# A change to a kernel

A Trainium2 kernel in raw Bass. Each change is traced through the code before it is run; then its result is given, and at the end why.

## The inputs

From the reference program:

~~~python
D_MODEL = 1024
BATCH = 1
SEQ = 512
DEPTH = 1
N_HEADS = 8
HEAD_DIM = 64
ATTN_WIDTH = N_HEADS * HEAD_DIM
MOBA_BLOCK = 256
MOBA_TOPK = 3
Q_CHUNK = 128
POOL_WINDOWS = (2, 4, 8, 16)
N_POOL_GROUPS = len(POOL_WINDOWS)
POOL_WIDTH = D_MODEL // 2
POOL_GROUP_IN = POOL_WIDTH // N_POOL_GROUPS
POOL_GROUP_OUT = D_MODEL // N_POOL_GROUPS
N_BRANCHES = 2
IN_PROJ_WIDTH = 3 * ATTN_WIDTH + POOL_WIDTH + N_BRANCHES * D_MODEL
N_EXPERT_GROUPS = 4
EXPERTS_PER_GROUP = 8
N_EXPERTS = N_EXPERT_GROUPS * EXPERTS_PER_GROUP
TOP_K_INNER = 2
EXPERT_HIDDEN = 256
N_ADA = 6
EPS = 1e-6
kernel_name = "hybrid_moba_pool_hiermoe_adaln"
_drawn_inputs = setup_inputs
def setup_inputs(seed: int = 0) -> dict:
    key = jax.random.key(seed)
    ks = jax.random.split(key, 24)
    f32 = jnp.float32
    L, D = DEPTH, D_MODEL
    def nrm(k, shape, s):
        return jax.random.normal(k, shape, f32) * s
    return {
        "x": nrm(ks[0], (BATCH, SEQ, D), 1.0),
        "c": nrm(ks[1], (BATCH, D), 1.0),
        "w_ada": nrm(ks[2], (L, D, N_ADA * D), 0.5 * D ** -0.5),
        "b_ada": nrm(ks[3], (L, N_ADA * D), 0.01),
        "norm1": 1.0 + nrm(ks[4], (L, D), 0.05),
        "w_in": nrm(ks[5], (L, D, IN_PROJ_WIDTH), D ** -0.5),
        "q_norm": 1.0 + nrm(ks[6], (L, HEAD_DIM), 0.05),
        "k_norm": 1.0 + nrm(ks[7], (L, HEAD_DIM), 0.05),
        "w_attn_up": nrm(ks[8], (L, ATTN_WIDTH, D), ATTN_WIDTH ** -0.5),
        "w_pool": nrm(ks[9], (L, N_POOL_GROUPS, POOL_GROUP_IN, POOL_GROUP_OUT), POOL_GROUP_IN ** -0.5),
        "pool_scale": 1.0 + nrm(ks[10], (L, D), 0.1),
        "w_out": nrm(ks[11], (L, D, D), D ** -0.5),
        "norm2": 1.0 + nrm(ks[12], (L, D), 0.05),
        "w_router_g": nrm(ks[13], (L, D, N_EXPERT_GROUPS), D ** -0.5),
        "b_router_g": nrm(ks[14], (L, N_EXPERT_GROUPS), 0.01),
        "w_router_e": nrm(ks[15], (L, D, N_EXPERTS), D ** -0.5),
        "b_router_e": nrm(ks[16], (L, N_EXPERTS), 0.01),
        "w1": nrm(ks[17], (L, N_EXPERT_GROUPS, EXPERTS_PER_GROUP, D, EXPERT_HIDDEN), D ** -0.5),
        "w3": nrm(ks[18], (L, N_EXPERT_GROUPS, EXPERTS_PER_GROUP, D, EXPERT_HIDDEN), D ** -0.5),
        "w2": nrm(ks[19], (L, N_EXPERT_GROUPS, EXPERTS_PER_GROUP, EXPERT_HIDDEN, D), EXPERT_HIDDEN ** -0.5),
    }
def setup_inputs(seed=0):
    import zlib
    import numpy as np
    out = dict(_drawn_inputs(seed))
    spreads = {}
    factors = {'b_ada': 4.5,
     'norm1': 5.324,
     'q_norm': 8.0,
     'k_norm': 8.0,
     'pool_scale': 3.319,
     'norm2': 3.939,
     'b_router_g': 8.0,
     'b_router_e': 8.0}
    for name, (base, spread) in spreads.items():
        noise = np.random.default_rng([zlib.crc32(name.encode()), seed]).standard_normal(out[name].shape)
        drawn = base * np.exp(spread * noise) if base else spread * noise
        out[name] = __import__('jax').numpy.asarray(drawn.astype(out[name].dtype))
    for name, factor in factors.items():
        out[name] = (out[name] * factor).astype(out[name].dtype)
    return out
~~~

## The kernel

This version passes the check below. Parts that the changes do not touch are left out, as marked.

~~~python
from contextlib import ExitStack
import concourse.bass as bass
from concourse import mybir
F32 = mybir.dt.float32
F32R = mybir.dt.float32r
BF16 = mybir.dt.bfloat16
I32 = mybir.dt.int32
ALU = mybir.AluOpType
ACT = mybir.ActivationFunctionType
AX = mybir.AxisListType
P = 128
T, D = 512, 1024
TT, KT = T // P, D // P
HEADS, HD = 8, 64
AW = HEADS * HD
HP = AW // P
PW = D // 2
WINDOWS = (2, 4, 8, 16)
NG, EPG = 4, 8
E = NG * EPG
F = 256
FT = F // P
SLOTS = 64
PAIRS = E // 2
MAXB = 2 * T // SLOTS
EPS = 1e-6
NEG = -1e30
# ... lines 28 to 33 stand in the diff
def hybrid_trunk(nc, x, c, w_ada, b_ada, norm1, w_in, q_norm, k_norm, w_attn_up, w_pool, pool_scale, w_out,
                 norm2, w_router_g, b_router_g, w_router_e, b_router_e, w1, w3, w2, out):
    x_v = x.rearrange("b (t p) d -> (b t) p d", p=P)
    out_v = out.rearrange("b (t p) d -> (b t) p d", p=P)
    ada_v = w_ada.rearrange("l (p k) n -> (l p) k n", k=KT)
    bada_v = b_ada.rearrange("l (j p k) -> (l p) j k", k=KT, p=P)
    win_v = w_in.rearrange("l (k p) n -> (l p) k n", p=P)
    wup_v = w_attn_up.rearrange("l (k p) n -> (l p) k n", p=P)
    wout_v = w_out.rearrange("l (k p) n -> (l p) k n", p=P)
    w1_v = w1.rearrange("l g e (p k) f -> (l g e) p (k f)", k=KT)
    w3_v = w3.rearrange("l g e (p k) f -> (l g e) p (k f)", k=KT)
    w2_v = w2.rearrange("l g e (p k) n -> (l g e) p (k n)", k=FT)
    xn2_d = nc.dram_tensor("xn2_scratch", (T, D), F32).ap()
    mod_d = nc.dram_tensor("mod_scratch", (2, D), F32).ap()
    y_d = nc.dram_tensor("y_scratch", (2 * T, D), F32).ap()
    y2_d = nc.dram_tensor("y_overflow", (2 * T, D), F32).ap()
    ctx = ExitStack()
    with ctx:
        def sb(name, shape, dt=F32):
            return ctx.enter_context(nc.sbuf_tensor(name, shape, dt))
        def sem(name):
            return ctx.enter_context(nc.semaphore(name))
        bank = ctx.enter_context(nc.psum_tensor("bank", [P, 8, CH], F32))
        xs = sb("xs", [P, TT, D])
# ... lines 58 to 60 left out
        late = sb("late", [P, 2 * 6144])
# ... lines 62 to 65 left out
        ROUTE = 3 * TT * E + 4 * E + 2 * TT
# ... lines 67 to 76 left out
        wr = sb("wr", [P, KT, NG + E])
        br = sb("br", [1, NG + E])
# ... lines 79 to 91 left out
        gidx = sb("gidx", [P, PAIRS], I32)
        sidx = sb("sidx", [P, PAIRS], I32)
        slotv = sb("slotv", [P, PAIRS, 4])
# ... lines 95 to 131 left out
        AR = arena[:, :]
        OU = late[:, 0:8192]
        MG = late[:, 8192:12288]
        mergedT = MG.rearrange("p (k t) -> p k t", k=KT)
        slot = [carve(AR, 0, 4096), OU[:, 0:4096], OU[:, 4096:8192], carve(AR, 4096, 4096),
                carve(AR, 18432, 4096)]
        qT = carve(AR, 8192, HP, T)
        kT = carve(AR, 10240, HP, T)
        vt = carve(AR, 12288, TT, AW)
        pT = carve(AR, 14336, 4, T)
        attnT = carve(AR, 16384, HP, T)
        sg = carve(AR, 18432, KT, T)
        qn = carve(AR, 22528, 2, AW)
        PT = carve(AR, 22528, 2, 2, TT, P)
        pw = sg[:, 2:4, :].rearrange("p a (b n) -> p (a b) n", b=2)
        ptmp = [sg[:, 4, :], sg[:, 5, :]]
        zeros = sg[:, 6, :]
        rows = [acc[:, v, 0:CH] for v in range(2)]
        sqbuf = probs[:, 0, 0, :]
        xn = MG.rearrange("p (t d) -> p t d", t=TT)
        xn2 = hT[:, :, :].rearrange("p a b -> p (a b)").rearrange("p (t d) -> p t d", t=TT)
        h2T = probs[:, :, :, :].rearrange("p a b c -> p (a b c)").rearrange("p (u k t) -> p u k t", u=2, k=KT)
# ... lines 154 to 159 stand in the diff
        xg = [HT[:, 0:D], HT[:, D:2 * D]]
        xgT = [carve(HT, 3072, KT, P), carve(HT, 2048, KT, P)]
        xg_of = lambda q: PR[:, D:2 * D] if q == 1 else xg[q % 2]
        xgT_of = lambda q: carve(PR, 0, KT, P) if q == 0 else xgT[q % 2]
        place0 = carve(g1b[:, :], 0, TT, 2, SLOTS)
        place = []
        for qs, starts in zip(IDX_GROUPS, ([g1b[:, 512 + 128 * t:] for t in range(TT)],
                                           [HT[:, 128 * t:] for t in range(TT)],
                                           [acc[:, 1, :], HT[:, 3072:], g1b[:, :], PR[:, 0:]])):
            e_ = 2 * len(qs)
            place.append([b[:, 0:e_ * SLOTS // 2].bitcast(BF16).rearrange("p (e s) -> p e s", e=e_) for b in starts])
        c32 = carve(PR, 1024, KT, 32)
        vecs = PR[0:32, 1280:1280 + P]
        halves = xv[:, 6:8]
        mod_rows = route[:, 0:CH]
        mod_cols = cols[:, 10:12, :]
        absb = carve(PR, 0, 2, CH)
        hs = [carve(g1b[:, :], 768, F), carve(g1b[:, :], 512, F)]
        hidT = carve(g1b[:, :], 0, 2, FT, P)
        th = carve(g1b[:, :], 0, 2, FT, SLOTS)
        sl = carve(g1b[:, :], 256, 2, FT, SLOTS)
        hid = carve(g1b[:, :], 512, 2, FT, SLOTS)
        iota_s = iotas[:, 0:SLOTS]
        iota_e = iotas[:, 64:64 + E]
        iota_g = iotas[:, 96:96 + NG]
        iota_b = iotas[:, 100:100 + MAXB]
        ring = [AR[:, 6144 * s:6144 * (s + 1)] for s in range(4)] + [late[:, 0:6144], late[:, 6144:12288]]
# ... lines 187 to 190 left out
        yg = carve(AR, 12288, TT, 2, D)
        yHL = nc.alloc_sbuf_tensor_at("y_parts", [P, LAST, 2, D], F32R, offset=arena_at + 4 * 20480)
        spreadT = nc.alloc_sbuf_tensor_at("slot_to_token", [P, LAST, TT, P], F32R, offset=hT_at + 4 * 1024)
# ... lines 194 to 212 left out
        em, eq1, maskf, rm = (work(TT, E) for _ in range(4))
        maskm = work(TT * E // 2).bitcast(BF16).rearrange("p (t e) -> p t e", t=TT)
        sums = work(TT * PAIRS * 2).bitcast(BF16).rearrange("p (t q c) -> p t q c", t=TT, q=PAIRS)
        tokg = work(PAIRS)
        work = worker(route[:, :], ROUTE)
        oh1, oh2, rk = (work(TT, E) for _ in range(3))
        cnt = work(E)
        nx = [work(E) for _ in range(3)]
        xsum = st[:, 0:2 * MAXB].rearrange("p (h b) -> p h b", h=2)
        posf = work(2, TT)
        xcmp = carve(wr[:, :, :].rearrange("p k n -> p (k n)"), 0, E // 2, MAXB)
        xem = wr[:, :, :].rearrange("p k n -> p (k n)")[:, 0:TT * E].rearrange("p (t e) -> p t e", t=TT)
# ... lines 225 to 317 left out
        w13_loaded = [sem(f"w13_loaded{i}") for i in range(RING)]
# ... lines 319 to 332 left out
        y_done = sem("y_done")
        y_drained = sem("y_drained")
        y_stored = [sem(f"y_stored{i}") for i in range(3)]
        yg_loaded = [sem(f"yg_loaded{i}") for i in range(TT)]
# ... lines 337 to 368 left out
        out_ready = sem("out_ready")
# ... lines 370 to 375 left out
        def overflow_blocks(eng, n, body, before=None, after=None):
# ... lines 377 to 383 left out
        def all_pairs(step, before_last=None, near_end=None):
            for q in range(PAIRS):
                if q == PAIRS - RING // 2 and before_last:
                    before_last()
                if q == PAIRS - 1 and near_end:
                    near_end()
# ... lines 390 to 407 left out
        def _(sp):
            sp.dma_start(cols[:, C_, :], c.rearrange("b (p k) -> (b p) k", k=KT)).then_inc(c_loaded, 16)
            for n, k in enumerate(CHUNKS):
                if n == 1:
                    for t in range(TT):
                        sp.dma_start(xs[:, t, :], x_v[t]).then_inc(x_loaded[t], 16)
                if n >= 4:
                    before = [m for m in range(n) if SLOT[m] == SLOT[n]]
                    old = CHUNKS[before[-1]] if before else None
                    if old is None:
                        pass
                    elif old[0] == "in":
# ... lines 420 to 422 left out
                        elif units <= U_P:
# ... lines 424 to 426 left out
                    elif old in ADA_NOW:
# ... lines 428 to 438 left out
                elif k[0] == "in":
                    src = win_v[:, :, CH * k[1]:CH * (k[1] + 1)]
                    dst = slot[SLOT[n]].rearrange("p (k n) -> p k n", k=KT)
                elif k[0] == "up":
                    src = wup_v
                    dst = slot[SLOT[n]].rearrange("p (k n) -> p k n", k=HP)
                else:
                    src = wout_v[:, :, CH * k[1]:CH * (k[1] + 1)]
                    dst = slot[SLOT[n]].rearrange("p (k n) -> p k n", k=KT)
                sp.dma_start(dst, src).then_inc(slot_loaded[SLOT[n]], 16)
            sp.wait_ge(side_drained, len(SIDE))
            def load13(e, s):
                sp.dma_start(w13[s][:, 0].rearrange("p k f -> p (k f)"), w1_v[e]).then_inc(w13_loaded[s], 16)
                sp.dma_start(w13[s][:, 1].rearrange("p k f -> p (k f)"), w3_v[e]).then_inc(w13_loaded[s], 16)
            def load13_half(e, s, half):
                n = KT * F // 2
                for w, src in enumerate((w1_v, w3_v)):
                    dst = w13[s][:, w].rearrange("p k f -> p (k f)")[:, n * half:n * (half + 1)]
                    sp.dma_start(dst, src[e][:, n * half:n * (half + 1)]).then_inc(
                        w13_loaded[s] if half else w13_first[s // 2], 16)
            def load2(e, fts=range(FT)):
                s = e % RING2
                if s < RING2 - 1:
                    if s < RING:
                        dst = ring[s][:, 0:2 * D] if s == 1 else ring[s][:, 4096:4096 + 2 * D]
                    else:
                        dst = extra[:, 0:2 * D]
                    sp.dma_start(dst, w2_v[e]).then_inc(w2_loaded[s], 16)
# ... lines 467 to 477 stand in the diff
                    load2(e + j)
            load13(0, 0)
            load2(0)
            load13(3, 3)
            load2(3)
            sp.wait_ge(yo_done, TT)
            load13(1, 1)
            load13(4, 4)
            load2(6)
            load2(7, range(1))
            for t in range(TT):
                if t == TT - 1:
                    sp.wait_ge(yo_done, 2 * TT)
                    load2(1)
                sp.wait_ge(xn2_ready, t + 1)
                sp.dma_start(xn2_d[P * t:P * (t + 1), :], xn2[:, t, :]).then_inc(xn2_stored, 16)
            load13(2, 2)
            load2(2)
            load2(4)
            load13(5, 5)
            load2(5)
            for q in range(2):
                for half in range(2):
                    sp.wait_ge(*((ab_done, q + 1) if half else (ab_half, q + 1)))
                    for s in (2 * q, 2 * q + 1):
                        load13_half(RING + s, s, half)
# ... lines 504 to 511 stand in the diff
                                 (w3_v, w13[0][:, 1].rearrange("p k f -> p (k f)")),
                                 (w2_v, ring[0][:, 4096:4096 + 2 * D])):
# ... lines 514 to 523 stand in the diff
                             ysb[1].unsqueeze(1).broadcast_to([P, 2 * T // P, D])).then_inc(y2_zeroed, 16)
            def overflow_rows():
                sp.wait_ge(x_all_stored, 1)
                for t in range(TT):
                    sp.dma_start(yg[:, t], y2_d[2 * P * t:2 * P * (t + 1), :].rearrange("(p j) d -> p j d", j=2)
                                 ).then_inc(y2_loaded, 16)
# ... lines 530 to 536 stand in the diff
            for n in range(2 * TT):
                t, w = n % TT, slice(CH * (n // TT), CH * (n // TT + 1))
                sp.wait_ge(out_ready, n + 1)
                sp.dma_start(out_v[t][:, w], xs[:, t, w]).then_inc(out_stored, 16)
            sp.wait_ge(out_stored, 16 * 2 * TT)
        @block.tensor
        def _(pe):
            mm = nc.tensor.matmul
            def chunk_here(k):
                pe.wait_ge(slot_loaded[slot_of(k)], 16 * turn_of(k))
            def x_transposes(ks, t):
                for k in ks:
                    last = nc.tensor.transpose(bank[:, k, P * t:P * (t + 1)],
                                               xn[:, t, P * k:P * (k + 1)], ident[:, :])
                last.then_inc(xT_ready, 1)
            def unit_half(u, h):
                ch = IN[u // 4]
                w = slot[slot_of(ch)].rearrange("p (k n) -> p k n", k=KT)
                if h == 0:
                    if u >= U_P:
                        pe.wait_ge(wL_ready, u - U_P + 1)
                    elif u == 0:
                        chunk_here(ch)
# ... lines 560 to 562 left out
                for k in range(4 * h, 4 * h + 4):
# ... lines 564 to 573 left out
                    elif u < U_P:
# ... lines 575 to 631 left out
            def side(*k):
# ... lines 633 to 636 left out
                elif n == FIRST_A + 1:
                    pe.wait_ge(attn_drained, STEPS)
                elif n > 0:
# ... lines 640 to 644 left out
                elif k[0] == "B":
# ... lines 646 to 651 left out
                elif k[0] == "cols":
# ... lines 653 to 669 left out
            def ada_rows(v, part_half):
                n = 2 * v + part_half
                w = slot[n].rearrange("p (k n) -> p k n", k=4)
                for kk in range(4):
                    if n == 3 and kk == 0:
                        pe.wait_ge(first_half_loaded, 16)
                    elif n < 3 or kk == 2:
# ... lines 677 to 739 left out
            def project(t, h):
# ... lines 741 to 743 left out
                ts = slice(P * t, P * (t + 1))
                for k in range(KT):
                    if t == 0:
                        pe.wait_ge(oL_ready, KT * h + k + 1)
                    mm(bank[:, n % 2, :], mH[:, k, ts], w_out_high(h, k), start=k == 0, stop=False)
                    mm(bank[:, n % 2, :], mH[:, k, ts], oL[:, h, k, :], start=False, stop=False)
                    last = mm(bank[:, n % 2, :], mL[:, k, ts], w_out_high(h, k), start=False, stop=k == KT - 1)
# ... lines 751 to 767 left out
            def project_first():
# ... lines 769 to 774 left out
                for t in range(2):
                    ts = slice(P * t, P * (t + 1))
# ... lines 777 to 779 left out
                    mm(bank[:, t, :], mH[:, KT - 1, ts], w_out_high(0, KT - 1), start=False, stop=False)
                    for k in range(KT):
                        if t == 0:
                            pe.wait_ge(mL_ready, k + 1)
                        mm(bank[:, t, :], mL[:, k, ts], w_out_high(0, k), start=False, stop=False)
# ... lines 785 to 814 left out
            def slot_sums(g, pairs=None):
                pe.wait_ge(place_ready, g + 1)
                for q in pairs or IDX_GROUPS[g]:
# ... lines 818 to 822 left out
                    if q >= STORED:
                        i = q - STORED
# ... lines 825 to 840 left out
            def gather_transposes(q):
                pe.wait_ge(xg_loaded[q % 2], 16 * ((q + 1) // 2))
                pe.wait_ge(xgT_ready, X0 + q)
                pe.wait_ge(xgT_act, q)
                for k in range(KT):
                    last = nc.tensor.transpose(bank[:, k // 4, P * (k % 4):P * (k % 4 + 1)],
                                               xg_of(q)[:, P * k:P * (k + 1)], ident[:, :])
                last.then_inc(xt_ready, 1)
            def gate_up(q):
                slots = [(2 * q + x) % RING for x in range(2)]
                if q in (RING // 2, RING // 2 + 1):
                    pe.wait_ge(w13_first[q - RING // 2], 64)
                for s in slots:
                    pe.wait_ge(w13_loaded[s], 32 * (2 * q // RING + 1))
                if q >= 1:
                    pe.wait_ge(xgT_ready, X0 + q + 1)
                    pe.wait_ge(xgT_act, q + 1)
                if q >= 2:
                    pe.wait_ge(hs_ready, q - 1)
                for k in range(KT):
                    if q == 0 and k == KT // 2:
                        first_rows(range(KT // 2, KT))
                        pe.wait_ge(xgT_act, 1)
                    if q == 0 and k < KT // 2:
                        pe.wait_ge(xgT_ready, k + 1)
                    for x, s in enumerate(slots):
                        last = mm(bank[SLOTS * x:SLOTS * (x + 1), 2 + q % 2, :].rearrange("p (w f) -> p w f", w=2),
                                  xgT_of(q)[:, k, SLOTS * x:SLOTS * (x + 1)], w13[s][:, :, k, :],
                                  start=k == 0, stop=k == KT - 1)
                    if q < 2 and k == KT // 2 - 1:
                        last.then_inc(ab_half, 1)
                    if q == 0 and k == KT - 3:
                        gather_transposes(1)
                    if q == 0 and k == KT - 2:
                        slot_sums(1)
# ... lines 876 to 882 stand in the diff
                pe.wait_ge(hs_ready, q + 1)
                if q >= 2:
                    pe.wait_ge(hid_ready, q - 1)
                for ft in range(FT):
# ... lines 887 to 893 stand in the diff
                slots2 = [(2 * q + x) % RING2 for x in range(2)]
                for s in slots2:
                    pe.wait_ge(w2_loaded[s], (16 if s < RING2 - 1 else 32) * (2 * q // RING2 + 1))
                if q >= 1:
                    pe.wait_ge(y_drained, q)
                for h in range(2):
                    for ft in range(FT):
                        for x, s in enumerate(slots2):
                            last = mm(bank[SLOTS * x:SLOTS * (x + 1), 6 + h, :],
                                      hidT[:, q % 2, ft, SLOTS * x:SLOTS * (x + 1)],
# ... lines 904 to 920 stand in the diff
            counts = []
            keep_warm(1, 5)
            pe.wait_ge(place0_ready, 1)
            first_rows(range(2))
# ... lines 925 to 936 stand in the diff
                pe.wait_ge(yL_ready, 2 + h)
                for n in range(TT * h, TT * (h + 1)):
                    spread(PAIRS - 1, n)
            def overflow(b):
                pe.wait_ge(x_place, b + 1)
                for n in range(2 * TT):
                    mm(bank[0:SLOTS, 0, 0:2], xplace[:, n, :], tokc[:, n % TT, :],
                       start=n == 0, stop=n == 2 * TT - 1)
                for n in range(TT, 2 * TT):
                    last = mm(bank[0:SLOTS, 0, 2:3], xplace[:, n, :], onesb[:, 0:1],
                              start=n == TT, stop=n == 2 * TT - 1)
                last.then_inc(x_idx_psum, 1)
                pe.wait_ge(x_rows, 16 * b + 16)
                for k in range(KT):
                    last = nc.tensor.transpose(bank[:, k // 4, P * (k % 4):P * (k % 4 + 1)],
                                               xg[0][:, P * k:P * (k + 1)], ident[:, :])
                last.then_inc(x_rowsT, 1)
                pe.wait_ge(x_in, b + 1)
                pe.wait_ge(x_loaded_w, 48 * b + 48)
                for k in range(KT):
                    r = slice(SLOTS * (k % 2), SLOTS * (k % 2 + 1))
                    last = mm(bank[r, 2, :].rearrange("p (w f) -> p w f", w=2), xgT[0][:, k, 0:SLOTS],
# ... lines 959 to 974 left out
        def _(act):
# ... lines 976 to 986 left out
            for t in range(TT):
                act.wait_ge(x_loaded[t], 16)
                sc.activation(xn[:, t, :], xs[:, t, :], ACT.Square, accum_out=st[:, t:t + 1]).then_inc(x_sq, 1)
# ... lines 990 to 1032 left out
            for u in range(UNITS):
# ... lines 1034 to 1036 left out
                if u in (1, U_V - 1):
# ... lines 1038 to 1042 left out
                    for k in range(KT):
                        if c_ == 2 and k < KT - 1:
                            act.wait_ge(cH_used, k + 1)
                        elif c_ == 2:
# ... lines 1047 to 1068 left out
                elif u < U_P:
                    sc.copy(vt[:, u - U_V, :], bank[:, u % 2, :]).then_inc(unit_drained_act, 1)
                elif u < U_GP:
# ... lines 1072 to 1107 left out
            def square(t):
# ... lines 1109 to 1111 left out
                sc.activation(xn2[:, t, :], xs[:, t, :], ACT.Square,
# ... lines 1113 to 1134 left out
            def modulate_gathered(q):
                if q >= 1:
                    act.wait_ge(xt_ready, q + 1)
                if q >= 2:
                    act.wait_ge(ab_done, q - 1)
                for k in range(KT // 2, KT):
                    if q == 0 and k == KT - 4:
                        act.wait_ge(x0_done, 3)
                    if q == 0 and k == KT - 2:
                        act.wait_ge(xt_ready, 1)
                    src = bank[:, 1, P * (k % 4):P * (k % 4 + 1)] if q else first_bank(k)
                    last = sc.activation(xgT_of(q)[:, k, :], src, ACT.Identity,
                                         bias=ab2[:, 1, k:k + 1], scale=ab2[:, 0, k:k + 1])
                last.then_inc(xgT_act, 1)
            def hidden_tanh(q):
                act.wait_ge(ab_done, q + 1)
                if q >= 2:
                    act.wait_ge(hT_done, q - 1)
                sc.activation(hs[q % 2], bank[:, 2 + q % 2, 0:F], ACT.Tanh, scale=0.5).then_inc(th_ready, 1)
            def hidden_copy(q):
                act.wait_ge(hT_done, q + 1)
                if q >= 2:
                    act.wait_ge(y_done, q - 1)
                sc.copy(hidT[:, q % 2].rearrange("p f s -> p (f s)"),
                        bank[:, 4 + q % 2, 0:FT * P]).then_inc(hid_ready, 1)
# ... lines 1160 to 1170 stand in the diff
                sc.copy(yHL[:, i, 0, w], ysb[(STORED + i) % 3][:, w]).then_inc(yH_ready, 1)
            counts = []
            def near_end():
                counts.append(overflow_count(act))
                for h in range(2):
                    y_high(0, h)
            act.wait_ge(yo_drained, 2 * TT)
# ... lines 1178 to 1184 stand in the diff
                act.wait_ge(x_ab, b + 1)
                sc.copy(absb[:, 0, :], bank[:, 2, :]).then_inc(x_ab_drained, 1)
                act.wait_ge(x_st, b + 1)
                sc.activation(th[:, 0].rearrange("p f s -> p (f s)"), bank[:, 4, 0:FT * SLOTS],
                              ACT.Tanh, scale=0.5).then_inc(x_th, 1)
            overflow_blocks(act, counts[0], overflow)
        @block.vector
        def _(dve):
            v = nc.vector
            count = [0]
            def link(ins):
                count[0] += 1
                ins.then_inc(chain, 1)
                dve.wait_ge(chain, count[0])
            def ada(i, steps=range(4)):
                k = ADA[i]
                part, half = k[1], k[2]
                b = {2: 0, 3: 1, 4: 0, 5: 1}[part]
                w = slot[slot_of(k)].rearrange("p (k n) -> p k n", k=4)
                if steps[0] == 0:
                    dve.wait_ge(slot_loaded[slot_of(k)], 16 * turn_of(k))
                    if half == 0 and part == 4:
                        dve.wait_ge(side_done, 2)
                    if half == 0 and part == 5:
# ... lines 1209 to 1232 left out
            for t in range(TT):
                v.tensor_scalar(xn[:, t, :], xs[:, t, :], st[:, 12 + t:13 + t], None, ALU.mult).then_inc(xn_ready, 1)
            dve.wait_ge(small_loaded, 16 * SMALL)
            link(v.tensor_scalar(qkg[:, 0:1], qkg[:, 0:1], HD ** -0.5, None, ALU.mult))
            def norm_cols(src, nrow, dst, jb_scale, jb_shift, done):
                link(v.tensor_tensor(dst[:, 1, :], src[:, 8:16], cols[:, BA + jb_shift, :], ALU.add))
                link(v.tensor_tensor(dst[:, 0, :], src[:, 0:8], cols[:, BA + jb_scale, :], ALU.add))
                v.scalar_tensor_tensor(out=dst[:, 0, :], in0=dst[:, 0, :], scalar=1.0, in1=cols[:, nrow, :],
                                       op0=ALU.add, op1=ALU.mult).then_inc(done, 1)
# ... lines 1242 to 1308 left out
            def side(*k):
# ... lines 1310 to 1316 left out
                elif k[0] == "cols":
                    r = slice(64 * k[1], 64 * (k[1] + 1))
                    v.tensor_copy(mod_rows[r], bank[r, b, :]).then_inc(side_drained, 1)
                elif k[0] == "B":
# ... lines 1321 to 1405 left out
            def residual(t, h):
# ... lines 1407 to 1413 left out
                v.tensor_tensor(xs[:, t, w], tmp, xs[:, t, w], ALU.add).then_inc(yo_drained, 1)
# ... lines 1415 to 1425 left out
            for t in range(TT + 1):
# ... lines 1427 to 1430 left out
                if t < TT:
# ... lines 1432 to 1435 left out
                    v.tensor_scalar(xn2[:, t, :].rearrange("q (k p) -> q p k", k=KT),
                                    xs[:, t, :].rearrange("q (p k) -> q p k", k=KT), st[:, 44 + t:45 + t], None,
# ... lines 1438 to 1441 left out
            S4, S32 = [P, TT, NG], [P, TT, E]
            lg = bank[:, 6, 0:TT * 36].rearrange("p (t n) -> p t n", t=TT)
            gl, el = lg[:, :, 0:NG], lg[:, :, NG:NG + E]
# ... lines 1445 to 1458 left out
            first_max(em, best1, E, iota_e, S32, eq1, score1, oh1)
# ... lines 1460 to 1462 left out
            first_max(em, best2, E, iota_e, S32, eq1, score1, oh2)
# ... lines 1464 to 1466 left out
            v.tensor_copy(sums[:, :, :, 0:2], tokb[:, :, :].unsqueeze(2).broadcast_to([P, TT, PAIRS, 2]))
            link(v.tensor_tensor(maskf, oh1, oh2, ALU.add))
            dve.wait_ge(rank_ready, 1)
            ranks = bank[:, 7, 0:TT * E].rearrange("p (t e) -> p t e", t=TT)
            link(v.scalar_tensor_tensor(out=rm.rearrange("p t e -> p (t e)"), in0=bank[:, 7, 0:TT * E],
# ... lines 1472 to 1476 left out
            def one_hot(g, ts):
                qs = IDX_GROUPS[g]
                es, n = slice(2 * qs[0], 2 * qs[-1] + 2), 2 * len(qs)
                for t in ts:
# ... lines 1481 to 1498 left out
            def weights_of_last():
                es, S = slice(2 * STORED, E), [P, TT, 2 * LAST]
# ... lines 1501 to 1507 left out
            def weights_by_slot():
# ... lines 1509 to 1514 left out
                v.tensor_copy(toks, tokg[:, STORED:PAIRS])
# ... lines 1516 to 1519 left out
            def modulate_gathered(q):
                if q >= 1:
                    dve.wait_ge(xt_ready, q + 1)
                if q >= 2:
                    dve.wait_ge(ab_done, q - 1)
                for k in range(KT // 2):
                    if q == 0 and k % 2 == 0:
                        dve.wait_ge(x0_done, k // 2 + 1)
                    src = bank[:, k // 4, P * (k % 4):P * (k % 4 + 1)] if q else first_bank(k)
                    last = v.tensor_scalar(xgT_of(q)[:, k, :], src,
                                           ab2[:, 0, k:k + 1], ab2[:, 1, k:k + 1], ALU.mult, ALU.add)
                    if q == 0 or k == KT // 2 - 1:
                        last.then_inc(xgT_ready, 1)
# ... lines 1533 to 1539 left out
            def drain_y(q):
                dve.wait_ge(y_done, q + 1)
                if q >= 3:
                    dve.wait_ge(y_stored[q % 3], 16 * (q // 3))
                for h in range(2):
                    w = slice(CH * h, CH * (h + 1))
                    last = v.tensor_tensor(ysb[q % 3][:, w], bank[:, 6 + h, :], g2b[:, w], ALU.mult)
                last.then_inc(y_drained, 1)
            def drain_last(i, halves_=range(2)):
                q = STORED + i
                dve.wait_ge(y_stored[q % 3], 16 * (q // 3))
                for h in halves_:
                    w = slice(CH * h, CH * (h + 1))
                    if q == PAIRS - 1 and h == 0:
# ... lines 1554 to 1562 left out
            def y_low(i, h):
                w = slice(CH * h, CH * (h + 1))
                dve.wait_ge(yH_ready, 2 * i + h + 1)
                last = v.tensor_tensor(yHL[:, i, 1, w], ysb[(STORED + i) % 3][:, w], yHL[:, i, 0, w].bitcast(F32),
                                       ALU.subtract)
                if i == 1 or h == 1:
                    last.then_inc(yL_ready, 1)
            def add_stored(t):
                for j in range(2):
                    last = v.scalar_tensor_tensor(out=xs[:, t, :], in0=yg[:, t, j, :], scalar=cw[:, j, t:t + 1],
                                                  in1=xs[:, t, :], op0=ALU.mult, op1=ALU.add)
                    link(last)
                return last
            counts = []
            def near_end():
                counts.append(overflow_count(dve))
                dve.wait_ge(tok_iota, 1)
                for i in range(LAST):
                    last = v.tensor_scalar(spreadT[:, i].rearrange("p t q -> p (t q)"), iota_t, toks[:, i:i + 1], None,
                                           ALU.is_equal)
                last.then_inc(spreadT_ready, 1)
            def step(q):
                if q == 1:
# ... lines 1586 to 1598 stand in the diff
            link(v.tensor_reduce(gsum, gexp, AX.X, ALU.add))
            link(v.reciprocal(gsum, gsum))
            dve.wait_ge(exp_out, 2)
            link(v.tensor_scalar(best1, edif, 1.0, None, ALU.add))
            link(v.reciprocal(best1, best1))
            link(v.tensor_tensor(cw[:, 0, :], best1, gsum, ALU.mult))
            link(v.tensor_tensor(cw[:, 1, :], cw[:, 0, :], edif, ALU.mult))
            weights_of_last()
            dve.wait_ge(xt_ready, 1)
            dve.wait_ge(xn2_stored, 16 * TT)
            one_hot(1, range(TT))
            modulate_gathered(1)
            indices(1)
            one_hot(2, range(1, 3))
            dve.wait_ge(ab_done, 1)
            one_hot(2, range(3, TT))
            def overflow_counts():
                link(v.tensor_scalar(nx[0], cnt, float(SLOTS), None, ALU.is_gt))
                for m in range(2, T // SLOTS):
                    link(v.scalar_tensor_tensor(out=nx[0], in0=cnt, scalar=float(SLOTS * m), in1=nx[0],
                                                op0=ALU.is_gt, op1=ALU.add))
                link(v.tensor_copy(nx[1], nx[0]))
                cur, s = 1, 1
                while s < E:
                    nxt = 3 - cur
                    v.tensor_copy(nx[nxt][:, 0:s], nx[cur][:, 0:s])
                    link(v.tensor_tensor(nx[nxt][:, s:E], nx[cur][:, s:E], nx[cur][:, 0:E - s], ALU.add))
                    cur, s = nxt, 2 * s
                incl = nx[cur]
                for h in range(2):
                    half = incl[:, E // 2 * h:E // 2 * (h + 1)]
                    S = [P, E // 2, MAXB]
# ... lines 1631 to 1633 left out
                link(v.tensor_scalar(xsum[:, 0, :], xsum[:, 0, :], float(E - 1), None, ALU.min))
                v.tensor_copy(xtab[:, 0:MAXB], xsum[:, 0, :])
                link(v.tensor_copy(xtab[:, MAXB:MAXB + 1], incl[:, E - 1:E]))
                v.tensor_scalar(xbase[:, :], cnt[:, 0:1], 0.0, float(E * SLOTS - 1), ALU.mult,
                                ALU.add).then_inc(xtab_ready, 1)
                dve.wait_ge(xtab_ready, 1)
                link(v.tensor_tensor(cnt, incl, nx[0], ALU.subtract))
                link(v.tensor_scalar(cnt, cnt, float(SLOTS), float((E - 1) * SLOTS), ALU.mult, ALU.add))
                link(v.tensor_scalar(nx[cur], iota_e, -float(SLOTS), float(E * SLOTS), ALU.mult, ALU.add))
                e64 = nx[cur]
                link(v.tensor_tensor(cnt, cnt, e64, ALU.subtract))
                link(v.tensor_scalar(xem, rk, float(SLOTS), None, ALU.is_ge))
                link(v.tensor_tensor(xem, xem, cnt.unsqueeze(1).broadcast_to(S32), ALU.mult))
                link(v.tensor_tensor(rk, rk, e64.unsqueeze(1).broadcast_to(S32), ALU.add))
                link(v.tensor_tensor(rk, rk, xem, ALU.add))
                for j, oh in enumerate((oh1, oh2)):
                    link(v.tensor_tensor(xem, rk, oh, ALU.mult))
                    link(v.tensor_reduce(posf[:, j, :], xem, AX.X, ALU.add))
            all_pairs(step, overflow_counts, near_end)
            for h in range(2):
                drain_last(1, range(h, h + 1))
            for h in range(2):
# ... lines 1656 to 1666 stand in the diff
                dve.wait_ge(x_steps, 8 * b + 1)
                v.tensor_tensor(xplace, bc(xrel[:, :], [P, 2 * TT, SLOTS], 2),
                                iota_s.unsqueeze(1).broadcast_to([P, 2 * TT, SLOTS]), ALU.is_equal).then_inc(x_place, 1)
                v.tensor_scalar(xbase[:, :], xbase[:, :], float(SLOTS), None, ALU.add).then_inc(x_steps, 1)
                dve.wait_ge(x_steps, 8 * b + 2)
                dve.wait_ge(x_idx_psum, b + 1)
                r = slice(0, SLOTS)
                v.tensor_copy(xv[r, 0:3], bank[r, 0, 0:3]).then_inc(x_steps, 1)
                dve.wait_ge(x_steps, 8 * b + 3)
                v.tensor_tensor(xv[r, 3:4], xv[r, 0:1], xv[r, 1:2], ALU.add).then_inc(x_steps, 1)
                dve.wait_ge(x_steps, 8 * b + 4)
                v.tensor_scalar(xv[r, 4:5], xv[r, 3:4], 0.0, float(OUT_OF_BOUNDS), ALU.is_equal,
                                ALU.mult).then_inc(x_steps, 1)
                dve.wait_ge(x_steps, 8 * b + 5)
                v.scalar_tensor_tensor(out=xv[r, 5:6], in0=xv[r, 4:5], scalar=-1.0, in1=xv[r, 3:4], op0=ALU.add,
                                       op1=ALU.add).then_inc(x_steps, 1)
                dve.wait_ge(x_steps, 8 * b + 6)
                v.tensor_copy(gidxx[r, :], xv[r, 5:6]).then_inc(x_steps, 1)
                v.scalar_tensor_tensor(out=sidxx[r, :], in0=xv[r, 5:6], scalar=2.0, in1=xv[r, 2:3], op0=ALU.mult,
                                       op1=ALU.add).then_inc(x_steps, 1)
                dve.wait_ge(x_steps, 8 * b + 8)
                v.tensor_copy(xv[r, 6:7], xv[r, 5:6]).then_inc(x_idx, 1)
# ... lines 1689 to 1710 left out
            def overflow_rows():
                dve.wait_ge(out_ready, 2 * TT)
                dve.wait_ge(y2_loaded, 16 * TT)
                for t in range(TT):
                    add_stored(t)
# ... lines 1716 to 1718 left out
        def _(pool):
# ... lines 1720 to 1757 left out
            g.iota(iota_e, pattern=[[-1, E]], base=E, **kw)
# ... lines 1759 to 1769 left out
            pool.dma_start(wr[:, :, NG:NG + E], w_router_e.rearrange("l (p k) n -> (l p) k n", k=KT)).then_inc(late_loaded, 16)
            pool.dma_start(br[:, 0:NG], b_router_g).then_inc(late_loaded, 16)
            pool.dma_start(br[:, NG:NG + E], b_router_e).then_inc(late_loaded, 16)
# ... lines 1773 to 1792 left out
            pool.dma_start(y_d.rearrange("(p n) (h d) -> p (n h) d", p=P, h=2),
# ... lines 1794 to 1812 left out
            def gather(dst, ix, done):
                pool.indirect_dma_start(out=dst, out_offset=None, in_=xn2_d,
                                        in_offset=bass.IndirectOffsetOnAxis(ap=ix, axis=0),
                                        bounds_check=T - 1, oob_is_err=False).then_inc(done, 16)
            def scatter(src, ix, done, table=y_d):
                pool.indirect_dma_start(out=table, out_offset=bass.IndirectOffsetOnAxis(ap=ix, axis=0), in_=src,
                                        in_offset=None, bounds_check=2 * T - 1, oob_is_err=False).then_inc(done, 16)
            pool.wait_ge(xn2_stored, 16 * TT)
            for q in range(1, STORED + 5):
# ... lines 1822 to 1827 left out
                if q < PAIRS:
# ... lines 1829 to 1834 left out
                if q == PAIRS - 1:
                    pool.wait_ge(xt_ready, PAIRS - 1)
# ... lines 1837 to 1870 left out
~~~

## The check

Each version is built for the chip and then run in the instruction-level simulator with its race detector on. The run must end, and the outputs must be finite and agree with the reference within bounds. A version can fail by a data race, a semaphore race, a deadlock, NaN or inf, wrong values, a read of memory that it has not written, or a refusal by the build. The simulator fills memory that was never written with NaN and refuses most reads of bytes that still belong to an earlier tile.

## Change 1, to the kernel above

~~~diff
--- before.py
+++ after.py
@@ -28,6 +28,8 @@
 CH = 512
 RING = 6
 RING2 = 8
+MIDDLE = 14
+TAIL = E - 4
 OUT_OF_BOUNDS = 4096
 LAST = 2
 STORED = PAIRS - LAST
@@ -154,6 +156,8 @@
         IDX_GROUPS = [range(0, 2), range(2, 4), range(4, PAIRS)]
         idx_bank = lambda g: bank[:, (4, 5, 7)[g], 192:]
         LASTW = TT * PAIRS
+        EARLY_ROWS = range(TT)
+        SPREAD_BANK = [2, 4, 0, 1, 3, 5, 6, 7]
         first_bank = lambda k: bank[:, (0, 1, 3, 6)[k // 2], P * (k % 2):P * (k % 2 + 1)]
         HT = hT[:, :, :].rearrange("p a b -> p (a b)")
         PR = probs[:, :, :, :].rearrange("p a b c -> p (a b c)")
@@ -467,11 +471,10 @@
                 else:
                     for ft in fts:
                         sp.dma_start(w2s[s][ft], w2_v[e][:, D * ft:D * (ft + 1)]).then_inc(w2_loaded[s], 16)
-            def load_pair(e):
+            def load13_pair(e):
                 sp.wait_ge(ab_done, e // 2 + 1 - RING // 2)
                 for j in range(2):
                     load13(e + j, (e + j) % RING)
-                load2_pair(e)
             def load2_pair(e):
                 sp.wait_ge(y_done, e // 2 + 1 - RING2 // 2)
                 for j in range(2):
@@ -504,8 +507,17 @@
             sp.wait_ge(idx_psum, len(IDX_GROUPS))
             load2(7, range(1, FT))
             load2_pair(RING2)
-            for e in range(RING + 4, E, 2):
-                load_pair(e)
+            for e in range(RING + 4, MIDDLE, 2):
+                load13_pair(e)
+                load2_pair(e)
+            for e in range(MIDDLE, TAIL, 2):
+                load13_pair(e)
+                load2_pair(e - 2)
+            load2_pair(TAIL - 2)
+            for e in range(TAIL, E, 2):
+                load13_pair(e)
+                if e < E - 2:
+                    load2_pair(e)
             def overflow(b):
                 e = sp.value_load(xtab[0:1, bass.ds(b, 1)], min_val=0, max_val=E - 1)
                 for src, dst in ((w1_v, w13[0][:, 0].rearrange("p k f -> p (k f)")),
@@ -514,10 +526,10 @@
                     sp.dma_start(dst, src[bass.ds(e, 1)].rearrange("o p n -> (o p) n")).then_inc(x_loaded_w, 16)
                 sp.wait_ge(x_y, b + 1)
                 sp.sem_inc(x_turns, 1)
-            def rows_of(table, done):
-                for t in range(TT):
-                    sp.dma_start(yg[:, t], table[2 * P * t:2 * P * (t + 1), :].rearrange("(p j) d -> p j d", j=2)
-                                 ).then_inc(done[t], 16)
+            def rows_of(ts):
+                for t in ts:
+                    sp.dma_start(yg[:, t], y_d[2 * P * t:2 * P * (t + 1), :].rearrange("(p j) d -> p j d", j=2)
+                                 ).then_inc(yg_loaded[t], 16)
             def overflow_zeros():
                 sp.wait_ge(x_zeros, 1)
                 sp.dma_start(y2_d.rearrange("(p n) d -> p n d", p=P),
@@ -530,7 +542,8 @@
                 sp.wait_ge(x_added, TT)
             for i in range(3):
                 sp.wait_ge(y_stored[i], 16 * len(range(i, STORED, 3)))
-            rows_of(y_d, yg_loaded)
+            rows_of(range(TT))
+            load2_pair(E - 2)
             n_over = overflow_count(sp)
             sp.wait_ge(y_done, PAIRS)
             overflow_blocks(sp, n_over, overflow, overflow_zeros, overflow_rows)
@@ -876,7 +889,7 @@
                     if q == 1 and k >= KT - 3:
                         n = 4 * (k - KT + 3)
                         slot_sums(2, IDX_GROUPS[2][n:n + 4])
-                    if q >= 1 and k == (KT - 1 if q == 1 else 3):
+                    if 1 <= q < END and k == (KT - 1 if q == 1 else 3):
                         hidden_transposes(q - 1)
                 last.then_inc(ab_done, 1)
             def hidden_transposes(q):
@@ -887,7 +900,7 @@
                     last = nc.tensor.transpose(bank[:, 4 + q % 2, P * ft:P * (ft + 1)], hs[q % 2][:, ft:F:FT],
                                                ident[:, :])
                 last.then_inc(hT_done, 1)
-            def down(q):
+            def down(q, between=None):
                 pe.wait_ge(hid_ready, q + 1)
                 if q == 0:
                     pe.wait_ge(sidx_ready, len(IDX_GROUPS))
@@ -904,17 +917,25 @@
                                       w2s[s][ft][:, CH * h:CH * (h + 1)], start=ft == 0, stop=ft == FT - 1)
                     if h == 0 and q == PAIRS - 1:
                         last.then_inc(y_half, 1)
+                    if h == 0 and between is not None:
+                        hidden_transposes(between)
                 last.then_inc(y_done, 1)
+            END = PAIRS - 2
             def step(q):
                 gate_up(q)
-                if 1 <= q < PAIRS - 1:
+                if 1 <= q < END:
                     gather_transposes(q + 1)
-                if q >= 1:
-                    down(q - 1)
+                    down(q - 1, q if q == END - 1 else None)
+                if q == END - 1:
+                    gather_transposes(PAIRS - 1)
+                    down(q)
+                if q == END:
+                    hidden_transposes(q)
+                    down(q)
             def spread(q, n):
                 i, t, w = q - STORED, n % TT, slice(CH * (n // TT), CH * (n // TT + 1))
                 for part in range(2):
-                    last = mm(bank[:, n, :], spreadT[:, i, t, :], yHL[:, i, part, w],
+                    last = mm(bank[:, SPREAD_BANK[n], :], spreadT[:, i, t, :], yHL[:, i, part, w],
                               start=i == 0 and part == 0, stop=i == LAST - 1 and part == 1)
                 if i == LAST - 1:
                     last.then_inc(spread_done, 1)
@@ -925,12 +946,14 @@
             slot_sums(0)
             first_rows(range(2, KT // 2))
             all_pairs(step, near_end=lambda: counts.append(overflow_count(pe)))
-            hidden_transposes(PAIRS - 1)
-            down(PAIRS - 1)
             pe.wait_ge(spreadT_ready, 1)
             pe.wait_ge(yL_ready, 1)
-            for n in range(6):
+            for n in range(4):
                 spread(STORED, n)
+            hidden_transposes(PAIRS - 1)
+            spread(STORED, 4)
+            down(PAIRS - 1)
+            spread(STORED, 5)
             for h in range(2):
                 pe.wait_ge(y_last, h + 1)
                 spread(STORED, 6 + h)
@@ -1160,11 +1183,17 @@
             def step(q):
                 if q == 0:
                     modulate_gathered(1)
-                else:
+                elif q < PAIRS - 2:
                     hidden_copy(q - 1)
                 hidden_tanh(q)
-                if 1 <= q < PAIRS - 1:
+                if 1 <= q < PAIRS - 2:
                     modulate_gathered(q + 1)
+                if q == PAIRS - 3:
+                    hidden_copy(q)
+                    modulate_gathered(PAIRS - 1)
+                if q == PAIRS - 2:
+                    hidden_copy(q)
+                    near_end()
             def y_high(i, h):
                 w = slice(CH * h, CH * (h + 1))
                 act.wait_ge(*((y_drained, STORED + 1) if i == 0 else (y_last, h + 1)))
@@ -1178,7 +1207,6 @@
             modulate_gathered(0)
             all_pairs(step)
             hidden_copy(PAIRS - 1)
-            near_end()
             for h in range(2):
                 y_high(1, h)
             def overflow(b):
@@ -1586,13 +1614,20 @@
                     indices(2)
                     weights_by_slot()
                 hidden(q)
-                if q == PAIRS - 1:
+                if 1 <= q < PAIRS - 2:
+                    modulate_gathered(q + 1)
+                    drain_y(q - 1)
+                if q == PAIRS - 3:
+                    modulate_gathered(PAIRS - 1)
+                    drain_y(q)
+                if q == PAIRS - 2:
                     drain_last(0)
                     for h in range(2):
                         y_low(0, h)
-                if 1 <= q < PAIRS - 1:
-                    modulate_gathered(q + 1)
-                    drain_y(q - 1)
+                if q == PAIRS - 1:
+                    for t in EARLY_ROWS:
+                        dve.wait_ge(yg_loaded[t], 16)
+                        add_stored(t)
             modulate_gathered(0)
             one_hot(2, range(1))
             dve.wait_ge(exp_out, 1)
@@ -1656,11 +1691,11 @@
                 y_low(1, h)
             for n in range(2 * TT):
                 t, w = n % TT, slice(CH * (n // TT), CH * (n // TT + 1))
-                if n < TT:
+                if n < TT and t > EARLY_ROWS[-1]:
                     dve.wait_ge(yg_loaded[t], 16)
                     add_stored(t)
                 dve.wait_ge(spread_done, n + 1)
-                v.tensor_tensor(xs[:, t, w], bank[:, n, :], xs[:, t, w], ALU.add).then_inc(out_ready, 1)
+                v.tensor_tensor(xs[:, t, w], bank[:, SPREAD_BANK[n], :], xs[:, t, w], ALU.add).then_inc(out_ready, 1)
             def overflow(b):
                 v.tensor_scalar(xrel[:, :], posf.rearrange("p j t -> p (j t)"), xbase[:, :], None,
                                 ALU.subtract).then_inc(x_steps, 1)
~~~

### Trace

1. Hunks in order.
 - Constants: `MIDDLE = 14`, `TAIL = E - 4` = 28.
 - `EARLY_ROWS` = rows 0..3; `SPREAD_BANK` permutes the eight PSUM banks for the spread sums.
 - SP: `load_pair` becomes `load13_pair`, which no longer calls `load2_pair`.
 - SP: one loop becomes three plus single calls; touches `w13`, `w2s`, `w13_loaded`, `w2_loaded`.
 - SP: `rows_of` reads `y_d` only, and `load2_pair(E - 2)` follows it.
 - PE: hidden transposes and downs near the end move (`END` = 14); spreads use `SPREAD_BANK` and interleave with the last down.
 - ACT: the copies of pairs 13 and 14, the modulation of pair 15 and `near_end` move.
 - DVE: modulations, drains and `add_stored` move; the final add reads the permuted bank.

2. Constants: E = 32, PAIRS = 16, RING = 6, RING2 = 8, LAST = 2, STORED = 14. The w13 load of expert e goes to slot e % 6, the w2 load to slot e % 8.

3. SP w2 loads: is each expert loaded exactly once? The prefix gives `load2` for 0 to 7, then `load2_pair(RING2)` gives 8 and 9.
 - `for e in range(RING + 4, MIDDLE, 2)` is range(10, 14, 2): e = 10, 12. It calls `load2_pair(10)` and `load2_pair(12)`.
 - `for e in range(MIDDLE, TAIL, 2)` is 14, 16, ..., 26, calling `load2_pair(e - 2)`: 12, 14, ..., 24.
 - Then `load2_pair(26)`; the last loop gives 28 with e = 28 and skips 30; `load2_pair(30)` comes after `rows_of`.
 Pair 12 appears twice, once at e = 12 of the first loop and once at e = 14 of the second. Every other pair appears once. The w13 loads go 10, 12, 14, ..., 30, each once.

4. What does the second load of pair 12 write? `load2(12)` has s = 4, which is below RING2 - 1 = 7 and below RING, so dst is `ring[4][:, 4096:4096 + 2 * D]`, with `.then_inc(w2_loaded[4], 16)`. `load2(13)` does the same in ring[5] and `w2_loaded[5]`. The bytes are the same weights, so the question is about order, not content.

5. Is the second write ordered after the first? The first pair-12 load follows `load13_pair(12)` (`ab_done` >= 6 + 1 - 3 = 4) and `y_done` >= 6 + 1 - 4 = 3. SP then does `load13_pair(14)`, waiting for `ab_done` >= 5, and the second `load2_pair(12)`, waiting for `y_done` >= 3, already met. No SP line between them waits on `w2_loaded[4]`. `ab_done` 5 comes from `gate_up(4)`, which waits on `w13_loaded` and the gathered rows, not on w2 slot 4; before it PE has only done downs up to pair 2. So nothing says that the first transfer has landed. The Trainium skill's DMA page states that two DMAs on the same engine or queue are not ordered in their writes and that only the completion semaphore orders them. Two writes to ring[4][:, 4096:6144] are therefore unordered.

6. Is the second write ordered against PE's reads? Pair 6 is experts 12 and 13, and `down(6)` takes slots2 = [4, 5]. Its wait is `(16) * (2 * q // RING2 + 1)` = 16 * (12 // 8 + 1) = 32. Counts on `w2_loaded[4]`: load of expert 4 gives 16, first load of 12 gives 32, the duplicate gives 48. The wait at 32 covers one load of expert 12 and leaves the duplicate free to write while `w2s[4][ft][...]` streams into the matmul. That read against that write is also unordered. The skill's DMA page further warns that increments of two DMAs in flight on one semaphore can fill the count together.

7. Later trips on slot 4. `down(10)` (experts 20, 21) waits for 16 * (20 // 8 + 1) = 48. That value is reached by the duplicate, before `load2(20)` need have landed; with it the count is 64. So PE may read expert 12's weights for expert 20. `load2_pair(20)` waits for `y_done` >= 7 and, behind `load13_pair(22)`, for `ab_done` >= 9, still well before `down(10)`, so stale values depend on timing. The lost guarantee is certain; the wrong number is only possible. `down(14)` (experts 28, 29) waits for 64 while the full set is 80: the same offset.

8. PE, ACT, DVE around pairs 13 to 15: does the new order close a cycle? In step 13 PE runs `gate_up(13)`, `gather_transposes(14)`, `down(12, 13)`, `gather_transposes(15)`, `down(13)`. `hidden_transposes(13)` inside `down(12)` needs `hs_ready` 14, from DVE's `hidden(13)`, which precedes its modulations. ACT does copy 12, tanh 13, modulate 14, copy 13, modulate 15. `gather_transposes(15)` needs `xgT_act` 15, given by modulate 14, before copy 13. `down(13)` needs `y_drained` 13, from `drain_y(12)`, placed before DVE's modulate 15. In step 14 `hidden_transposes(14)` needs `hs_ready` 15, and `down(14)` needs `hid_ready` 15 and `y_drained` 14, all supplied earlier or in the same step. ACT's `near_end` needs `y_drained` 15, from `drain_last(0)`, whose lines are left out in part. No cycle shows.

9. Spread banks. Spread 0 to 3 use banks 2, 4, 0, 1. Bank 2 last held `gate_up(14)`; `hidden_transposes(14)` waited for `hs_ready` 15. Bank 4 held transposes of pair 14, copied before `hid_ready` 15, which `down(14)` waited for. Banks 0 and 1 held the gather of pair 15, drained before `gate_up(15)` by its `xgT_ready` and `xgT_act` waits. Spread 4 in bank 3 follows `hidden_transposes(15)`, waiting for `hs_ready` 16; spread 5 in bank 5 follows `down(15)`, waiting for `hid_ready` 16. Banks 6 and 7 wait on `y_last`. All are ordered.

10. `yg` at AR 12288..20480 covers ring slots 2 and part of 3. `rows_of` still waits on all 14 scatters through `y_stored`, so `down(13)`, the last reader of w2 slot 2, is over. `yHL` from 20480 overlaps slot 3, last read at pair 13; `y_high(0, h)` waits for `y_drained` 15. DVE's early `add_stored` waits for `yg_loaded[t]`. `load2_pair(30)` waits on `y_done` >= 12, and slots 6 and 7 had pair 22/23 in pair 11, whose down is the twelfth.

11. Ranking. The doubled load of pair 12 is the earliest fault, around steps 4 to 7 of 16, and holds on every schedule: nothing orders its writes with the first copy's writes, nor with PE's reads in `down(6)`. The read of slots 4 and 5 in `down(6)` beside the duplicate write is a second face of the same fault, met when PE reaches it; stale weights at pair 10 rank lower, being timing. The forecast is a data race on w2 slots 4 and 5.

Verdict before the run: it fails with a data race (chance of passing: 4 in 100).

### Result

The version failed with a data race.

~~~text
RaceCondition: Single-core race (core 0)
WRITE(late) without proper synchronization with prior op WRITE(late) that updates w2_loaded4 to 32, but this WRITE only waited on w2_loaded4 >= 16. Both are SDMA packets (numbered per (queue, engine) ring, over the whole run, in the order their producers registered them): prior is packets on HWDGE queue of SP (qSPDynamicHW) engines 0,1,2,3,4,5,6,7,8,9,10,11,12,13,14,15 (#82 on engine 0); current is packets on HWDGE queue of SP (qSPDynamicHW) engines 0,1,2,3,4,5,6,7,8,9,10,11,12,13,14,15 (#88 on engine 0): same ring (engine 0), but no packet from #82 up to (not including) #88 carries DMB or WB, [cut]
Prior Instruction I-185 :  SP DMACopy wait:S[y_done]>=3 out=[dt.float32@late_set+4096:[[12288, 128], [1, 2048]]] in=[dt.float32@in_w2_dram_set+3145728:[[2048, 128], [1, 2048]]] queue=qSPDynamicHW mode=Copy oob_is_err=True cce_op=AluOpType.bypass single_packet=False ant_dge_precooked=True  update:S[w2_loaded4]+=16
Current Instruction I-193 :  SP DMACopy wait:S[y_done]>=3 out=[dt.float32@late_set+4096:[[12288, 128], [1, 2048]]] in=[dt.float32@in_w2_dram_set+3145728:[[2048, 128], [1, 2048]]] queue=qSPDynamicHW mode=Copy oob_is_err=True cce_op=AluOpType.bypass single_packet=False ant_dge_precooked=True  update:S[w2_loaded4]+=16
~~~

## Why change 1 failed

Another version passed the same check. Against the failing version:

~~~diff
--- before.py
+++ after.py
@@ -512,7 +512,8 @@
                 load2_pair(e)
             for e in range(MIDDLE, TAIL, 2):
                 load13_pair(e)
-                load2_pair(e - 2)
+                if e > MIDDLE:
+                    load2_pair(e - 2)
             load2_pair(TAIL - 2)
             for e in range(TAIL, E, 2):
                 load13_pair(e)
~~~

The change splits the weight loads, and the two loops overlap by one pair. `for e in range(RING + 4, MIDDLE, 2)` runs e = 10 and 12 and ends with `load2_pair(12)`. `for e in range(MIDDLE, TAIL, 2)` starts at 14 and calls `load2_pair(e - 2)`, again 12. `load2(12)` fills `ring[4][:, 4096:4096 + 2 * D]`, the `late` region in the message.

Both calls wait only for `y_done` >= 6 + 1 - 4 = 3. That implies `down(2)` ran after `w2_loaded[4]` reached 16, so SP knows 16. The first copy (I-185) raises it to 32, the second (I-193) is issued without that wait, and two writes of the same bytes are unordered. The message states this; the DMA page states the rule: one ring does not order writes, only the completion semaphore does.

The guard `if e > MIDDLE:` drops the duplicate. Each pair is then loaded once, slot 4 counts 16, 32, 48, 64, and each wait matches its load: a cure. The original `load_pair` issued each pair once.

The duplicate writes equal bytes, but it shifts the count: `down(10)` waits for 48, which it can reach before `load2(20)` lands. A chip loses that guarantee and could read stale weights (not run).

The trace in hindsight. The forecast was right. Step 3 decided it, by listing the `e` values of each loop and finding pair 12 twice; step 5 found that SP waits on nothing that covers the first copy. The message confirms the `y_done` wait of 3 and the slot 4 write against write. Steps 6 and 7 named further faces, a read of slot 4 beside the duplicate write and waits one load behind; the message reports neither, and the passing version has neither, since the duplicate is gone. Step 8 leaned on partly left-out lines, as it said; the other version, whose PE, ACT and DVE lines are the same, passed, which bears out its finding of no cycle and the orders that steps 9 and 10 found, for the simulator only.

To carry over. When a loop of loads is split with shifted indices, list every index each piece issues, and check that each buffer is loaded once per turn and that its semaphore count still matches the waits.
